# A change to a kernel

A Trainium2 kernel in Tile for eight cores. Each change is traced through the code before it is run; then its result is given, and at the end why.

## The inputs

From the reference program:

~~~python
D_MODEL = 1024
BATCH = 1
SEQ = 1024
DEPTH = 1
SB_HEADS = 8
SB_HEAD_DIM = D_MODEL // SB_HEADS
SB_WIDTH = SB_HEADS * SB_HEAD_DIM
SB_BLOCK = 128
HG_HEADS = 8
HG_KEY_DIM = 128
HG_VAL_DIM = D_MODEL // HG_HEADS
HG_KEY_WIDTH = HG_HEADS * HG_KEY_DIM
HG_VAL_WIDTH = HG_HEADS * HG_VAL_DIM
HG_CHUNK = 64
N_BRANCHES = 2
RMS_EPS = 1e-6
IN_WIDTHS = (SB_WIDTH, SB_WIDTH, SB_WIDTH, SB_WIDTH,
             HG_KEY_WIDTH, HG_KEY_WIDTH, HG_VAL_WIDTH, HG_VAL_WIDTH,
             N_BRANCHES * D_MODEL)
IN_WIDTH = sum(IN_WIDTHS)
kernel_name = "hybrid_stickbreak_hgrn2_gated"
_drawn_inputs = setup_float32
def setup_float32(seed: int = 0) -> dict:
    key = jax.random.key(0)
    ks = jax.random.split(key, 11)
    f32 = jnp.float32
    x = jax.random.normal(ks[0], (BATCH, SEQ, D_MODEL), f32)
    norm_g = 1.0 + 0.02 * jax.random.normal(ks[1], (DEPTH, D_MODEL), f32)
    w_in = jax.random.normal(ks[2], (DEPTH, D_MODEL, IN_WIDTH), f32) * D_MODEL ** -0.5
    b_gate = 0.1 * jax.random.normal(ks[3], (DEPTH, N_BRANCHES * D_MODEL), f32)
    lb_logits = 0.5 * jax.random.normal(ks[4], (DEPTH + 1, HG_HEADS, HG_KEY_DIM), f32)
    hg_norm_g = 1.0 + 0.02 * jax.random.normal(ks[5], (DEPTH, HG_HEADS, HG_VAL_DIM), f32)
    w_sb_proj = jax.random.normal(ks[6], (DEPTH, SB_WIDTH, D_MODEL), f32) * SB_WIDTH ** -0.5
    w_hg_proj = jax.random.normal(ks[7], (DEPTH, HG_VAL_WIDTH, D_MODEL), f32) * HG_VAL_WIDTH ** -0.5
    w_out = jax.random.normal(ks[8], (DEPTH, D_MODEL, D_MODEL), f32) * D_MODEL ** -0.5
    final_norm_g = 1.0 + 0.02 * jax.random.normal(ks[9], (D_MODEL,), f32)
    return {"x": x, "norm_g": norm_g, "w_in": w_in, "b_gate": b_gate, "lb_logits": lb_logits,
            "hg_norm_g": hg_norm_g, "w_sb_proj": w_sb_proj, "w_hg_proj": w_hg_proj,
            "w_out": w_out, "final_norm_g": final_norm_g}
def setup_float32(seed=0):
    import zlib
    import numpy as np
    out = dict(_drawn_inputs(seed))
    spreads = {}
    factors = {'norm_g': 4.786,
     'b_gate': 4.224,
     'lb_logits': 3.246,
     'hg_norm_g': 8.0,
     'final_norm_g': 2.849}
    for name, (base, spread) in spreads.items():
        noise = np.random.default_rng([zlib.crc32(name.encode()), seed]).standard_normal(out[name].shape)
        drawn = base * np.exp(spread * noise) if base else spread * noise
        out[name] = __import__('jax').numpy.asarray(drawn.astype(out[name].dtype))
    for name, factor in factors.items():
        out[name] = (out[name] * factor).astype(out[name].dtype)
    return out
def setup_inputs():
    return {k: jnp.asarray(v).astype(jnp.bfloat16) for k, v in setup_float32(0).items()}
~~~

## The kernel

This version passes the check below.

~~~python
import numpy as np
import ml_dtypes
from concourse import mybir, bass
from concourse.libnrt import get_dma_mask_from_physical, physical_to_logical_core_id
from concourse.kernels.custom_comms.operand import DstId, remote_transfer
F32 = mybir.dt.float32
BF = mybir.dt.bfloat16
U16 = mybir.dt.uint16
ALU = mybir.AluOpType
AF = mybir.ActivationFunctionType
PSUM = bass.MemoryType.PSUM
GROUP = [list(range(8))]
SCALE = 128.0 ** -0.5
EPS = 1e-6
NCH = 8
def input_shard_spec():
    return {}
def rank_dst(arm, r):
    lg = arm.logical - arm.logical % 8 + r
    for pnc in range(8):
        phys = (int(arm) // 8) * 8 + pnc
        if physical_to_logical_core_id(phys % 128, arm.node_id_4) == lg:
            return phys, DstId(rid=arm.pa.rid, pnc=pnc)
    raise AssertionError
def _consts():
    ident = np.eye(128, dtype=np.float32).astype(ml_dtypes.bfloat16)
    q = np.arange(128)
    neg = np.where(q[None, :] < q[:, None], 0.0, -1e30).astype(np.float32).astype(ml_dtypes.bfloat16)
    s = np.arange(128)[:, None]
    t = np.arange(128)[None, :]
    masks = [(s == t)]
    for h in (1, 2, 4, 8, 16, 32, 64):
        masks.append((s // (2 * h) == t // (2 * h)) & (s % (2 * h) < h) & (t % (2 * h) >= h))
    masks = np.stack(masks, axis=1).astype(np.uint16)
    return ident, neg, masks
def kernel(tc, ins, outs):
    nc = tc.nc
    V, S, T, P, SP = nc.vector, nc.scalar, nc.tensor, nc.gpsimd, nc.sync
    pid = SP.partition_id()
    x, w_in = ins["x"], ins["w_in"]
    ident_np, neg_np, masks_np = _consts()
    ident_d = nc.inline_tensor(ident_np, name="c_ident")
    neg_d = nc.inline_tensor(neg_np, name="c_neg")
    masks_d = nc.inline_tensor(masks_np, name="c_masks")
    with tc.sbuf_pool(name="sb", bufs=1) as sb, tc.sbuf_pool(name="wk", bufs=2) as wk, \
         tc.psum_pool(name="ps", bufs=2) as ps:
        ident = sb.tile([128, 128], BF, name="ident")
        xs = []
        for i in range(8):
            xi = sb.tile([128, 1024], BF, name=f"x{i}", tag=f"x{i}")
            xs.append(xi)
        small = sb.tile([16, 128], BF, name="small")
        wg = {}
        win = w_in[0].rearrange("(k p) c -> p k c", p=128)
        def load_group(g, name):
            t = sb.tile([128, 8, 128], BF, name=name)
            SP.dma_start(out=t[:], in_=win[:, :, bass.ds(pid * 128 + g * 1024, 128)])
            wg[name] = t
        def load_x(i):
            SP.dma_start(out=xs[i][:], in_=x[0, i * 128:(i + 1) * 128, :])
        load_x(0)
        S.dma_start(out=ident[:], in_=ident_d[:])
        S.dma_start(out=small[0:8, :], in_=ins["norm_g"][0].rearrange("(k p) -> k p", p=128))
        load_x(1)
        load_x(2)
        load_x(3)
        load_group(5, "wf")
        load_group(4, "whq")
        small2 = sb.tile([16, 128], BF, name="small2")
        SP.dma_start(out=small2[0:2, :], in_=ins["lb_logits"][:, bass.ds(pid, 1), :].rearrange("a b p -> (a b) p"))
        SP.dma_start(out=small2[2:4, :], in_=ins["b_gate"][0, bass.ds(pid * 256, 256)].rearrange("(k p) -> k p", p=128))
        SP.dma_start(out=small2[4:5, :], in_=ins["hg_norm_g"][0, bass.ds(pid, 1), :])
        load_x(4)
        load_group(0, "wq")
        load_x(5)
        load_group(1, "wk")
        load_x(6)
        load_x(7)
        masks = sb.tile([128, 8, 128], U16, name="masks")
        SP.dma_start(out=masks[:], in_=masks_d[:])
        neg = sb.tile([128, 128], BF, name="neg")
        SP.dma_start(out=neg[:], in_=neg_d[:])
        wvi = sb.tile([128, 8, 2, 128], BF, name="wvi", tag="w4a")
        SP.dma_start(out=wvi[:, :, 0, :], in_=win[:, :, bass.ds(pid * 128 + 2048, 128)])
        SP.dma_start(out=wvi[:, :, 1, :], in_=win[:, :, bass.ds(pid * 128 + 6144, 128)])
        load_group(7, "whz")
        load_group(3, "wz")
        wgate = sb.tile([128, 8, 256], BF, name="wgate", tag="w4b")
        SP.dma_start(out=wgate[:], in_=win[:, :, bass.ds(pid * 256 + 8192, 256)])
        xo = sb.tile([128, 1024], BF, name="xo", tag="x0")
        wproj = {}
        for nm in ("w_hg_proj", "w_sb_proj", "w_out"):
            t = sb.tile([128, 8, 1024], BF, name=nm)
            src = ins[nm][0].rearrange("(k p) c -> p k c", p=128)
            for hf in range(2):
                SP.dma_start(out=t[:, hf * 4:hf * 4 + 4], in_=src[:, hf * 4:hf * 4 + 4])
            wproj[nm] = t
        SP.dma_start(out=xo[:], in_=x[0, bass.ds(pid * 128, 128), :])
        gfin = sb.tile([128, 1024], BF, name="gfin", tag="x1")
        fg = ins["final_norm_g"]
        SP.dma_start(out=gfin[:], in_=fg[:].unsqueeze(0).broadcast_to([128, 1024]))
        warm = sb.tile([128, 512], BF, name="warm")
        V.memset(warm[:], 0.0)
        zero = sb.tile([128, 1], F32, name="zero")
        V.memset(zero[:], 0.0)
        wact = sb.tile([128, 1], F32, name="wact")
        S.activation(out=wact[:], in_=zero[:], func=AF.Sigmoid)
        nhalf = sb.tile([128, 8], F32, name="nhalf")
        P.memset(nhalf[:], -0.5)
        cols = sb.tile([128, 8], F32, name="cols")
        cols2 = sb.tile([128, 5], F32, name="cols2")
        lbt = sb.tile([128, 4], F32, name="lbt")
        def warm_up(n):
            wps = ps.tile([128, 512], F32, name="wps", tag="A")
            for i in range(n):
                T.matmul(wps[:], lhsT=warm[:, 0:128], rhs=warm[:], start=True, stop=True)
        def rsqrt_mean(out, sumsq, n, cnt):
            V.tensor_scalar(out=out, in0=sumsq, scalar1=1.0 / cnt, scalar2=EPS, op0=ALU.mult, op1=ALU.add)
            P.tensor_tensor(out=out, in0=out, in1=nhalf[:, 0:n], op=ALU.pow)
        hT = sb.tile([128, 8, 1024], BF, name="hT", tag="big")
        diags = []
        ss = sb.tile([128, 8, 4], F32, name="ss")
        def norm_tile(i):
            junk = wk.tile([128, 1024], BF, name="junk")
            S.activation(out=junk[:, 0:512], in_=xs[i][:, 0:512], func=AF.Square, accum_out=ss[:, i, 0:1])
            V.scalar_tensor_tensor(out=junk[:, 512:1024], in0=xs[i][:, 512:1024], scalar=1.0, in1=xs[i][:, 512:1024],
                                   op0=ALU.mult, op1=ALU.mult, accum_out=ss[:, i, 1:2])
            V.tensor_scalar(out=ss[:, i, 2:3], in0=ss[:, i, 0:1], scalar1=ss[:, i, 1:2], scalar2=1024.0 * EPS,
                            op0=ALU.add, op1=ALU.add)
            P.tensor_tensor(out=ss[:, i, 3:4], in0=ss[:, i, 2:3], in1=nhalf[:, 0:1], op=ALU.pow)
            dg = sb.tile([128, 128], BF, name=f"dg{i}")
            V.tensor_scalar(out=dg[:], in0=ident[:], scalar1=ss[:, i, 3:4], scalar2=32.0, op0=ALU.mult, op1=ALU.mult)
            diags.append(dg)
        def small_cols():
            cps = ps.tile([128, 512], F32, name="cps", tag="D")
            T.matmul(cps[:, 0:8], lhsT=small[0:8, :], rhs=ident[0:8, 0:8], start=True, stop=True)
            V.tensor_copy(out=cols[:, 0:8], in_=cps[:, 0:8])
        def small_cols2():
            cps = ps.tile([128, 512], F32, name="cps", tag="D")
            T.matmul(cps[:, 0:5], lhsT=small2[0:5, :], rhs=ident[0:5, 0:5], start=True, stop=True)
            V.tensor_copy(out=cols2[:], in_=cps[:, 0:5])
            V.tensor_tensor(out=lbt[:, 3:4], in0=cols2[:, 0:1], in1=cols2[:, 1:2], op=ALU.subtract)
            S.activation(out=lbt[:, 0:1], in_=lbt[:, 3:4], func=AF.Sigmoid)
            S.activation(out=lbt[:, 1:2], in_=lbt[:, 3:4], func=AF.Sigmoid, scale=-1.0)
            V.tensor_scalar(out=lbt[:, 2:3], in0=lbt[:, 1:2], scalar1=-1.0, scalar2=None, op0=ALU.mult)
        def transpose_half(hf):
            for k in range(8):
                tp = ps.tile([128, 512], F32, name="tp", tag="BCD"[k % 3])
                for i in range(4):
                    T.matmul(tp[:, i * 128:(i + 1) * 128], lhsT=xs[hf * 4 + i][:, k * 128:(k + 1) * 128],
                             rhs=diags[hf * 4 + i][:], start=True, stop=True)
                dst = hT[:, k, hf * 512:(hf + 1) * 512]
                if k % 2 == 0:
                    V.tensor_scalar(out=dst, in0=tp[:], scalar1=cols[:, k:k + 1], scalar2=None, op0=ALU.mult)
                else:
                    S.activation(out=dst, in_=tp[:], func=AF.Copy, scale=cols[:, k:k + 1])
        def proj(w, hf, c0=0):
            t = ps.tile([128, 512], F32, name="pj", tag="A")
            for k in range(8):
                T.matmul(t[:], lhsT=w[:, k, c0:c0 + 128], rhs=hT[:, k, hf * 512:(hf + 1) * 512],
                         start=(k == 0), stop=(k == 7))
            return t
        QK = [sb.tile([128, 2, 512], BF, name=f"QK{i}") for i in range(2)]
        Aa = [sb.tile([128, 512], F32, name=f"Aa{i}") for i in range(2)]
        Ab = [sb.tile([128, 256], F32, name=f"Ab{i}") for i in range(2)]
        def hg_fq(hf):
            t = proj(wg["wf"], hf)
            sig = wk.tile([128, 512], F32, name="sig")
            S.activation(out=sig[:], in_=t[:], func=AF.Sigmoid)
            P.tensor_scalar(out=Aa[hf][:], in0=sig[:], scalar1=lbt[:, 1:2], scalar2=lbt[:, 0:1], op0=ALU.mult, op1=ALU.add)
            V.tensor_scalar(out=QK[hf][:, 1], in0=sig[:], scalar1=lbt[:, 2:3], scalar2=lbt[:, 1:2], op0=ALU.mult, op1=ALU.add)
            t = proj(wg["whq"], hf)
            sg = wk.tile([128, 512], BF, name="sg")
            S.activation(out=sg[:], in_=t[:], func=AF.Sigmoid)
            V.tensor_tensor(out=QK[hf][:, 0], in0=t[:], in1=sg[:], op=ALU.mult)
        scf = [sb.tile([128, 4, 128], BF, name=f"scf{i}") for i in range(2)]
        for i in range(2):
            P.memset(scf[i][:], 0.0)
        def level_scores(hf, li):
            h = 0 if li == 0 else 2 ** (li - 1)
            t0 = 64 if h == 64 else 0
            t = ps.tile([128, 4, 128], F32, name="lv", tag="D")
            for c in range(4):
                o = c * 128
                T.matmul(t[:, c, t0:128], lhsT=QK[hf][:, 1, o:o + 128], rhs=QK[hf][:, 0, o + t0:o + 128], start=True, stop=True)
            if h < 32:
                V.copy_predicated(out=scf[hf][:], mask=masks[:, li, :].unsqueeze(1).broadcast_to([128, 4, 128]), data=t[:])
            else:
                for p0 in range(0, 128, 2 * h):
                    S.activation(out=scf[hf][p0:p0 + h, :, p0 + h:p0 + 2 * h], in_=t[p0:p0 + h, :, p0 + h:p0 + 2 * h], func=AF.Copy)
        cur, nxt = list(Aa), list(Ab)
        def level(hf, li):
            level_scores(hf, li)
            if li == 0:
                V.tensor_tensor(out=QK[hf][:, 0, :], in0=QK[hf][:, 0, :], in1=Aa[hf][:], op=ALU.mult)
                return
            h = 2 ** (li - 1)
            nb = 512 // (2 * h)
            a = cur[hf][:, 0:512 // h].rearrange("p (b two) -> p b two", two=2)
            q_r = QK[hf][:, 0, :].rearrange("p (b two h) -> p b two h", two=2, h=h)[:, :, 1, :]
            k_l = QK[hf][:, 1, :].rearrange("p (b two h) -> p b two h", two=2, h=h)[:, :, 0, :]
            V.tensor_tensor(out=q_r, in0=q_r, in1=a[:, :, 0:1].broadcast_to([128, nb, h]), op=ALU.mult)
            V.tensor_tensor(out=k_l, in0=k_l, in1=a[:, :, 1:2].broadcast_to([128, nb, h]), op=ALU.mult)
            V.tensor_tensor(out=nxt[hf][:, 0:nb], in0=a[:, :, 0], in1=a[:, :, 1], op=ALU.mult)
            cur[hf], nxt[hf] = nxt[hf], cur[hf]
        qT = sb.tile([128, 1024], BF, name="qT")
        kT = sb.tile([128, 1024], BF, name="kT")
        def sb_qk(hf):
            for nm, dst in (("wq", qT), ("wk", kT)):
                t = proj(wg[nm], hf)
                S.activation(out=dst[:, hf * 512:(hf + 1) * 512], in_=t[:], func=AF.Copy)
        warm_up(8)
        small_cols()
        warm_up(5)
        for i in range(4):
            norm_tile(i)
        transpose_half(0)
        small_cols2()
        hg_fq(0)
        for i in range(4, 8):
            norm_tile(i)
        sb_qk(0)
        transpose_half(1)
        hg_fq(1)
        for li in (0, 1):
            for hf in range(2):
                level(hf, li)
        sb_qk(1)
        vi = sb.tile([128, 8, 2, 128], BF, name="vi")
        for g in range(4):
            t = ps.tile([128, 2, 256], F32, name="pj", tag="A")
            for j in range(2):
                c = g * 2 + j
                for k in range(8):
                    T.matmul(t[:, j, :], lhsT=hT[:, k, c * 128:(c + 1) * 128], rhs=wvi[:, k].rearrange("p a b -> p (a b)"),
                             start=(k == 0), stop=(k == 7))
            S.activation(out=vi[:, g * 2:g * 2 + 2].rearrange("p a b c -> p a (b c)"), in_=t[:], func=AF.Copy)
        def a2a(dst, src, pat):
            with tc.collective(replica_groups=GROUP, shared_outs=[dst[:]], sems=1) as cc:
                (recv,) = cc.sems
                inc = cc.remote_dma_broadcast_einops(dst[:], src[:], remote_sem=recv, rearrange=pat)
                cc.wait_inc(recv, inc, acquire=[dst[:]])
        Sbf = sb.tile([128, 7, 128], BF, name="Sbf")
        S32 = sb.tile([128, 7, 128], F32, name="S32")
        KT = sb.tile([128, 8, 128], BF, name="KT")
        def hg_state():
            tp = ps.tile([128, 8, 128], BF, name="tpk", tag="C")
            for c in range(8):
                T.transpose(tp[:, c, :], QK[c // 4][:, 1, (c % 4) * 128:(c % 4 + 1) * 128], ident[:])
            S.activation(out=KT[:], in_=tp[:], func=AF.Copy)
            for g in range(2):
                t = ps.tile([128, 4, 128], F32, name="dS", tag="D")
                n = 4 if g == 0 else 3
                for j in range(n):
                    c = g * 4 + j
                    T.matmul(t[:, j, :], lhsT=KT[:, c, :], rhs=vi[:, c, 1, :], start=True, stop=True)
                for j in range(n):
                    c = g * 4 + j
                    if c == 0:
                        V.tensor_copy(out=S32[:, 0, :], in_=t[:, 0, :])
                    else:
                        V.scalar_tensor_tensor(out=S32[:, c, :], in0=S32[:, c - 1, :], scalar=cur[g][:, j:j + 1], in1=t[:, j, :],
                                               op0=ALU.mult, op1=ALU.add)
                    S.activation(out=Sbf[:, c, :], in_=S32[:, c, :], func=AF.Copy)
        oraw = sb.tile([128, 8, 128], BF, name="oraw", tag="x3")
        osb = sb.tile([128, 8, 128], BF, name="osb", tag="x7")
        def att_block(i):
            n = 128 * (i + 1)
            beta = wk.tile([128, 1024], BF, name="beta")
            om = wk.tile([128, 1024], F32, name="om")
            pb = wk.tile([128, 1026], BF, name="pb")
            ql = qT[:, i * 128:(i + 1) * 128]
            for c0 in range(0, n, 512):
                c1 = min(n, c0 + 512)
                z = ps.tile([128, 512], F32, name="z", tag="B")
                d0 = c1 if c1 < n else n - 128
                if d0 > c0:
                    T.matmul(z[:, 0:d0 - c0], lhsT=ql, rhs=kT[:, c0:d0], start=True, stop=True)
                if c1 == n:
                    T.matmul(z[:, d0 - c0:n - c0], lhsT=ql, rhs=kT[:, d0:n], start=True, stop=False)
                    T.matmul(z[:, d0 - c0:n - c0], lhsT=ident[:], rhs=neg[:], start=False, stop=True)
                S.activation(out=om[:, c0:c1], in_=z[:, 0:c1 - c0], func=AF.Sigmoid, scale=-SCALE)
                S.activation(out=beta[:, c0:c1], in_=z[:, 0:c1 - c0], func=AF.Sigmoid, scale=SCALE)
            V.memset(pb[:, n + 1:n + 2], 1.0)
            V.tensor_tensor_scan(out=pb[:, 1:n + 1][:, ::-1], data0=om[:, 0:n][:, ::-1],
                                 data1=zero[:, 0:1].broadcast_to([128, n]), initial=1.0, op0=ALU.mult, op1=ALU.add)
            V.tensor_tensor(out=beta[:, 0:n], in0=beta[:, 0:n], in1=pb[:, 2:n + 2], op=ALU.mult)
            tp = ps.tile([128, 8, 128], BF, name="tpw", tag="C")
            wT = wk.tile([128, 8, 128], BF, name="wT")
            for j in range(i + 1):
                T.transpose(tp[:, j, :], beta[:, j * 128:(j + 1) * 128], ident[:])
            S.activation(out=wT[:, 0:i + 1], in_=tp[:, 0:i + 1], func=AF.Copy)
            o = ps.tile([128, 128], F32, name="o", tag="D")
            for j in range(i + 1):
                T.matmul(o[:], lhsT=vi[:, j, 0, :], rhs=wT[:, j, :], start=(j == 0), stop=(j == i))
            S.activation(out=oraw[:, i, :], in_=o[:], func=AF.Copy)
        sz = sb.tile([128, 1024], BF, name="sz")
        shz = sb.tile([128, 1024], BF, name="shz")
        def silu_proj(w, dst, hf):
            t = proj(w, hf)
            sl = slice(hf * 512, hf * 512 + 512)
            sg = wk.tile([128, 512], BF, name="sg")
            S.activation(out=sg[:], in_=t[:], func=AF.Sigmoid)
            S.activation(out=dst[:, sl], in_=t[:], func=AF.Copy)
            V.tensor_tensor(out=dst[:, sl], in0=dst[:, sl], in1=sg[:], op=ALU.mult)
        for li, i in ((2, 7), (3, 6), (4, 5), (5, 4), (6, 3), (7, 2)):
            for hf in range(2):
                level(hf, li)
            att_block(i)
        hg_state()
        for i in (1, 0):
            att_block(i)
        gate = sb.tile([128, 8, 2, 128], BF, name="gate")
        gate_r = sb.tile([128, 8, 2, 128], BF, name="gate_r")
        for hv in range(2):
            for hf in range(2):
                t = proj(wgate, hf, hv * 128)
                S.activation(out=gate[:, hf * 4:hf * 4 + 4, hv, :], in_=t[:].rearrange("p (a b) -> p a b", b=128),
                             func=AF.Sigmoid, bias=cols2[:, 2 + hv:3 + hv])
        a2a(gate_r[:].rearrange("p r a b -> p r (a b)"), gate[:].rearrange("p r a b -> p r (a b)"), "R P S F -> S P R F")
        for hf in range(2):
            silu_proj(wg["whz"], shz, hf)
        hss = sb.tile([128, 8], F32, name="hss")
        hrs = sb.tile([128, 8], F32, name="hrs")
        on = sb.tile([128, 8, 128], BF, name="on")
        ohg = sb.tile([128, 8, 128], BF, name="ohg")
        for g in range(2):
            t = ps.tile([128, 4, 128], F32, name="ho", tag="D")
            for j in range(4):
                c = g * 4 + j
                T.matmul(t[:, j, :], lhsT=scf[g][:, j, :], rhs=vi[:, c, 1, :], start=True, stop=(c == 0))
                if c:
                    T.matmul(t[:, j, :], lhsT=QK[g][:, 0, j * 128:(j + 1) * 128], rhs=Sbf[:, c - 1, :], start=False, stop=True)
            for j in range(4):
                jk = wk.tile([128, 128], BF, name="jk")
                S.activation(out=jk[:], in_=t[:, j, :], func=AF.Square, accum_out=hss[:, g * 4 + j:g * 4 + j + 1])
            gs = slice(g * 4, g * 4 + 4)
            rsqrt_mean(hrs[:, gs], hss[:, gs], 4, 128.0)
            V.tensor_tensor(out=on[:, gs, :], in0=t[:], in1=hrs[:, gs].unsqueeze(2).broadcast_to([128, 4, 128]), op=ALU.mult)
            tp = ps.tile([128, 4, 128], BF, name="tpo", tag="C")
            for j in range(4):
                T.transpose(tp[:, j, :], on[:, g * 4 + j, :], ident[:])
            V.scalar_tensor_tensor(out=ohg[:, gs, :], in0=tp[:], scalar=cols2[:, 4:5],
                                   in1=shz[:].rearrange("p (c t) -> p c t", c=8)[:, gs, :], op0=ALU.mult, op1=ALU.mult)
        rhg = sb.tile([128, 8, 128], BF, name="rhg")
        a2a(rhg, ohg, "R P S F -> S P R F")
        for hf in (1, 0):
            silu_proj(wg["wz"], sz, hf)
        for hf in (1, 0):
            V.tensor_tensor(out=osb[:, hf * 4:hf * 4 + 4].rearrange("p a b -> p (a b)"),
                            in0=oraw[:, hf * 4:hf * 4 + 4].rearrange("p a b -> p (a b)"), in1=sz[:, hf * 512:hf * 512 + 512], op=ALU.mult)
        rsb = sb.tile([128, 8, 128], BF, name="rsb")
        a2a(rsb, osb, "R P S F -> S P R F")
        rsb = sb.tile([128, 8, 128], BF, name="rsb")
        a2a(rsb, osb, "R P S F -> S P R F")
        yT = sb.tile([128, 8, 128], BF, name="yT", tag="x4")
        y1 = sb.tile([128, 8, 128], BF, name="y1", tag="x5")
        y2 = sb.tile([128, 8, 128], BF, name="y2", tag="x6")
        for nm, r, y, g0 in (("w_hg_proj", rhg, y2, 4), ("w_sb_proj", rsb, y1, 0)):
            for g in range(2):
                t = ps.tile([128, 4, 128], F32, name="u", tag=(("C", "D"), ("A", "A"))[g0 == 0][g])
                for j in range(4):
                    c = g * 4 + j
                    for e in range(8):
                        T.matmul(t[:, j, :], lhsT=wproj[nm][:, e, c * 128:(c + 1) * 128], rhs=r[:, e, :],
                                 start=(e == 0), stop=(e == 7))
                gs = slice(g * 4, g * 4 + 4)
                gv = gate_r[:, g0 + g * 2:g0 + g * 2 + 2].rearrange("p a b c -> p (a b) c")
                V.tensor_tensor(out=y[:, gs, :], in0=t[:], in1=gv, op=ALU.mult)
        for g in range(2):
            gs = slice(g * 4, g * 4 + 4)
            V.tensor_tensor(out=yT[:, gs, :], in0=y1[:, gs, :], in1=y2[:, gs, :], op=ALU.add)
        res = sb.tile([128, 1024], F32, name="res", tag="w4a")
        rg = sb.tile([128, 1024], F32, name="rg", tag="w4b")
        fss = sb.tile([128, 6], F32, name="fss")
        pieces = [(0, 512), (512, 256), (768, 256)]
        for n, (c0, w) in enumerate(pieces):
            sl = slice(c0, c0 + w)
            t = ps.tile([128, 512], F32, name="pj", tag="B")
            for c in range(8):
                T.matmul(t[:, 0:w], lhsT=yT[:, c, :], rhs=wproj["w_out"][:, c, sl], start=(c == 0), stop=(c == 7))
            V.tensor_tensor(out=res[:, sl], in0=t[:, 0:w], in1=xo[:, sl], op=ALU.add)
            junk = wk.tile([128, 1024], BF, name="junk")
            S.activation(out=junk[:, 0:w], in_=res[:, sl], func=AF.Square, accum_out=fss[:, n:n + 1])
            V.tensor_tensor(out=rg[:, sl], in0=res[:, sl], in1=gfin[:, sl], op=ALU.mult)
            if n == 1:
                V.tensor_tensor(out=fss[:, 3:4], in0=fss[:, 0:1], in1=fss[:, 1:2], op=ALU.add)
        V.tensor_scalar(out=fss[:, 4:5], in0=fss[:, 3:4], scalar1=fss[:, 2:3], scalar2=1024.0 * EPS,
                        op0=ALU.add, op1=ALU.add)
        P.tensor_tensor(out=fss[:, 5:6], in0=fss[:, 4:5], in1=nhalf[:, 0:1], op=ALU.pow)
        fin = sb.tile([128, 1024], BF, name="fin", tag="x2")
        V.tensor_scalar(out=fin[:, 0:640], in0=rg[:, 0:640], scalar1=fss[:, 5:6], scalar2=32.0, op0=ALU.mult, op1=ALU.mult)
        V.tensor_scalar(out=fss[:, 4:5], in0=fss[:, 5:6], scalar1=32.0, scalar2=None, op0=ALU.mult)
        S.activation(out=fin[:, 640:1024], in_=rg[:, 640:1024], func=AF.Copy, scale=fss[:, 4:5])
        allo = sb.tile([128, 8, 1024], BF, name="allo", tag="big")
        P.memset(allo[:], 0.0)
        with tc.collective(replica_groups=GROUP, shared_outs=[allo[:]], sems=7) as cc:
            for arm in tc.SwitchCoreId([mybir.EngineType.Pool], n=128):
                me = arm.logical % 8
                phys, d = rank_dst(arm, 0)
                if me:
                    mask = get_dma_mask_from_physical(int(arm) % 128, phys % 128)
                    cc.remote_dma_fused([remote_transfer(dst_ids=[d], dma_engine_mask=mask, remote_sem=cc.sems[me - 1].sem,
                                                         src=fin[:], dst=allo[:, me])])
                else:
                    cc.wait_entry_barrier(synchronizes=[allo[:]])
                    for r in (1, 4, 2, 5, 3, 6, 7):
                        phys, d = rank_dst(arm, r)
                        mask = get_dma_mask_from_physical(phys % 128, int(arm) % 128)
                        cc.wait_inc(cc.sems[r - 1], bin(mask).count("1"), acquire=[allo[:, r]])
        SP.dma_start(out=outs[0][0, 0:128, :], in_=fin[:])
        for n, r in enumerate((1, 4, 2, 5, 3, 6, 7)):
            (SP, S)[n % 2].dma_start(out=outs[0][0, r * 128:(r + 1) * 128, :], in_=allo[:, r, :])
~~~

## The check

Each version is built for the chip and then run in the instruction-level simulator with its race detector on. The run must end, and the outputs must be finite and agree with the reference within bounds. A version can fail by a data race, a semaphore race, a deadlock, NaN or inf, wrong values, a read of memory that it has not written, or a refusal by the build. The simulator fills memory that was never written with NaN and refuses most reads of bytes that still belong to an earlier tile. Tile gives a tile its slot at its first write; tiles of one tag take their slots in the order in which the code first writes them, while other ready work may be reordered; a deadlock over slots is found when the kernel is built.

## Change 1, to the kernel above

~~~diff
--- before.py
+++ after.py
@@ -53,7 +53,7 @@
         wg = {}
         win = w_in[0].rearrange("(k p) c -> p k c", p=128)
         def load_group(g, name):
-            t = sb.tile([128, 8, 128], BF, name=name)
+            t = sb.tile([128, 8, 128], BF, name=name, tag=name)
             SP.dma_start(out=t[:], in_=win[:, :, bass.ds(pid * 128 + g * 1024, 128)])
             wg[name] = t
         def load_x(i):
@@ -227,14 +227,6 @@
                 level(hf, li)
         sb_qk(1)
         vi = sb.tile([128, 8, 2, 128], BF, name="vi")
-        for g in range(4):
-            t = ps.tile([128, 2, 256], F32, name="pj", tag="A")
-            for j in range(2):
-                c = g * 2 + j
-                for k in range(8):
-                    T.matmul(t[:, j, :], lhsT=hT[:, k, c * 128:(c + 1) * 128], rhs=wvi[:, k].rearrange("p a b -> p (a b)"),
-                             start=(k == 0), stop=(k == 7))
-            S.activation(out=vi[:, g * 2:g * 2 + 2].rearrange("p a b c -> p a (b c)"), in_=t[:], func=AF.Copy)
         def a2a(dst, src, pat):
             with tc.collective(replica_groups=GROUP, shared_outs=[dst[:]], sems=1) as cc:
                 (recv,) = cc.sems
@@ -303,23 +295,31 @@
             S.activation(out=sg[:], in_=t[:], func=AF.Sigmoid)
             S.activation(out=dst[:, sl], in_=t[:], func=AF.Copy)
             V.tensor_tensor(out=dst[:, sl], in0=dst[:, sl], in1=sg[:], op=ALU.mult)
-        for li, i in ((2, 7), (3, 6), (4, 5), (5, 4), (6, 3), (7, 2)):
+        def lv2(li):
             for hf in range(2):
                 level(hf, li)
-            att_block(i)
+        lv2(2)
+        att_block(7)
+        lv2(3)
+        for g in range(4):
+            t = ps.tile([128, 2, 256], F32, name="pj", tag="A")
+            for j in range(2):
+                c = g * 2 + j
+                for k in range(8):
+                    T.matmul(t[:, j, :], lhsT=hT[:, k, c * 128:(c + 1) * 128], rhs=wvi[:, k].rearrange("p a b -> p (a b)"),
+                             start=(k == 0), stop=(k == 7))
+            S.activation(out=vi[:, g * 2:g * 2 + 2].rearrange("p a b c -> p a (b c)"), in_=t[:], func=AF.Copy)
+        lv2(4)
+        att_block(6)
+        lv2(5)
+        att_block(5)
+        lv2(6)
+        lv2(7)
         hg_state()
-        for i in (1, 0):
-            att_block(i)
-        gate = sb.tile([128, 8, 2, 128], BF, name="gate")
-        gate_r = sb.tile([128, 8, 2, 128], BF, name="gate_r")
-        for hv in range(2):
-            for hf in range(2):
-                t = proj(wgate, hf, hv * 128)
-                S.activation(out=gate[:, hf * 4:hf * 4 + 4, hv, :], in_=t[:].rearrange("p (a b) -> p a b", b=128),
-                             func=AF.Sigmoid, bias=cols2[:, 2 + hv:3 + hv])
-        a2a(gate_r[:].rearrange("p r a b -> p r (a b)"), gate[:].rearrange("p r a b -> p r (a b)"), "R P S F -> S P R F")
+        att_block(4)
         for hf in range(2):
             silu_proj(wg["whz"], shz, hf)
+        att_block(3)
         hss = sb.tile([128, 8], F32, name="hss")
         hrs = sb.tile([128, 8], F32, name="hrs")
         on = sb.tile([128, 8, 128], BF, name="on")
@@ -342,17 +342,35 @@
                 T.transpose(tp[:, j, :], on[:, g * 4 + j, :], ident[:])
             V.scalar_tensor_tensor(out=ohg[:, gs, :], in0=tp[:], scalar=cols2[:, 4:5],
                                    in1=shz[:].rearrange("p (c t) -> p c t", c=8)[:, gs, :], op0=ALU.mult, op1=ALU.mult)
-        rhg = sb.tile([128, 8, 128], BF, name="rhg")
-        a2a(rhg, ohg, "R P S F -> S P R F")
+        att_block(2)
+        att_block(1)
+        att_block(0)
+        gate = sb.tile([128, 8, 2, 128], BF, name="gate")
+        gate_r = sb.tile([128, 8, 2, 128], BF, name="gate_r")
+        for hv in range(2):
+            for hf in range(2):
+                t = proj(wgate, hf, hv * 128)
+                S.activation(out=gate[:, hf * 4:hf * 4 + 4, hv, :], in_=t[:].rearrange("p (a b) -> p a b", b=128),
+                             func=AF.Sigmoid, bias=cols2[:, 2 + hv:3 + hv])
+        a2a(gate_r[:].rearrange("p r a b -> p r (a b)"), gate[:].rearrange("p r a b -> p r (a b)"), "R P S F -> S P R F")
         for hf in (1, 0):
             silu_proj(wg["wz"], sz, hf)
         for hf in (1, 0):
             V.tensor_tensor(out=osb[:, hf * 4:hf * 4 + 4].rearrange("p a b -> p (a b)"),
                             in0=oraw[:, hf * 4:hf * 4 + 4].rearrange("p a b -> p (a b)"), in1=sz[:, hf * 512:hf * 512 + 512], op=ALU.mult)
+        rhg = sb.tile([128, 8, 128], BF, name="rhg")
+        a2a(rhg, ohg, "R P S F -> S P R F")
         rsb = sb.tile([128, 8, 128], BF, name="rsb")
         a2a(rsb, osb, "R P S F -> S P R F")
         rsb = sb.tile([128, 8, 128], BF, name="rsb")
         a2a(rsb, osb, "R P S F -> S P R F")
+        land = {}
+        for r, tag in ((1, "wf"), (2, "whq"), (3, "wq"), (4, "wk"), (5, "whz")):
+            land[r] = sb.tile([128, 1024], BF, name=f"land{r}", tag=tag)
+        l67 = sb.tile([128, 2, 1024], BF, name="land67", tag="w4a")
+        land[6], land[7] = l67[:, 0], l67[:, 1]
+        for r in (1, 2, 3, 4, 6, 7, 5):
+            P.memset(land[r][:], 0.0)
         yT = sb.tile([128, 8, 128], BF, name="yT", tag="x4")
         y1 = sb.tile([128, 8, 128], BF, name="y1", tag="x5")
         y2 = sb.tile([128, 8, 128], BF, name="y2", tag="x6")
@@ -370,8 +388,8 @@
         for g in range(2):
             gs = slice(g * 4, g * 4 + 4)
             V.tensor_tensor(out=yT[:, gs, :], in0=y1[:, gs, :], in1=y2[:, gs, :], op=ALU.add)
-        res = sb.tile([128, 1024], F32, name="res", tag="w4a")
-        rg = sb.tile([128, 1024], F32, name="rg", tag="w4b")
+        rr = sb.tile([128, 2, 1024], F32, name="rr", tag="big")
+        res, rg = rr[:, 0], rr[:, 1]
         fss = sb.tile([128, 6], F32, name="fss")
         pieces = [(0, 512), (512, 256), (768, 256)]
         for n, (c0, w) in enumerate(pieces):
@@ -392,22 +410,20 @@
         V.tensor_scalar(out=fin[:, 0:640], in0=rg[:, 0:640], scalar1=fss[:, 5:6], scalar2=32.0, op0=ALU.mult, op1=ALU.mult)
         V.tensor_scalar(out=fss[:, 4:5], in0=fss[:, 5:6], scalar1=32.0, scalar2=None, op0=ALU.mult)
         S.activation(out=fin[:, 640:1024], in_=rg[:, 640:1024], func=AF.Copy, scale=fss[:, 4:5])
-        allo = sb.tile([128, 8, 1024], BF, name="allo", tag="big")
-        P.memset(allo[:], 0.0)
-        with tc.collective(replica_groups=GROUP, shared_outs=[allo[:]], sems=7) as cc:
+        with tc.collective(replica_groups=GROUP, shared_outs=[land[r][:] for r in range(1, 6)] + [l67[:]], sems=7) as cc:
             for arm in tc.SwitchCoreId([mybir.EngineType.Pool], n=128):
                 me = arm.logical % 8
                 phys, d = rank_dst(arm, 0)
                 if me:
                     mask = get_dma_mask_from_physical(int(arm) % 128, phys % 128)
                     cc.remote_dma_fused([remote_transfer(dst_ids=[d], dma_engine_mask=mask, remote_sem=cc.sems[me - 1].sem,
-                                                         src=fin[:], dst=allo[:, me])])
+                                                         src=fin[:], dst=land[me][:])])
                 else:
-                    cc.wait_entry_barrier(synchronizes=[allo[:]])
+                    cc.wait_entry_barrier(synchronizes=[land[r][:] for r in range(1, 8)])
                     for r in (1, 4, 2, 5, 3, 6, 7):
                         phys, d = rank_dst(arm, r)
                         mask = get_dma_mask_from_physical(phys % 128, int(arm) % 128)
-                        cc.wait_inc(cc.sems[r - 1], bin(mask).count("1"), acquire=[allo[:, r]])
+                        cc.wait_inc(cc.sems[r - 1], bin(mask).count("1"), acquire=[land[r][:]])
         SP.dma_start(out=outs[0][0, 0:128, :], in_=fin[:])
         for n, r in enumerate((1, 4, 2, 5, 3, 6, 7)):
-            (SP, S)[n % 2].dma_start(out=outs[0][0, r * 128:(r + 1) * 128, :], in_=allo[:, r, :])
+            (SP, S)[n % 2].dma_start(out=outs[0][0, r * 128:(r + 1) * 128, :], in_=land[r][:])
~~~

### Trace

1. The hunks, in order.
   - `load_group`: adds `tag=name`, giving tags wf, whq, wq, wk, whz, wz, each 8*128*2 = 2048 B per partition.
   - The `vi` loop is removed from behind `sb_qk(1)`; the line `vi = sb.tile(...)` stays.
   - The level/attention loop becomes `lv2` calls and `att_block` calls, with the `vi` loop between `lv2(3)` and `lv2(4)`. `hg_state` follows `lv2(7)`. The gate block and its `a2a` leave this place; `att_block(4)` and `att_block(3)` surround the `whz` silu.
   - `att_block(2)`, `(1)`, `(0)`, then gate and its `a2a`, come after the `ohg` loop; `a2a(rhg, ohg, ...)` moves behind the `osb` multiplies.
   - New `land` tiles on tags wf, whq, wq, wk, whz and `l67` on w4a, with Pool memsets.
   - `res` and `rg` become views of `rr` on tag big.
   - `allo` disappears; the last collective and the output DMAs use `land`.

2. Tags of `load_group`. Are two tiles now forced into one slot early? Each of the six names occurs once among the loads, so each tag has one tile until the `land` tiles. No load waits on another load through these tags. This closes on the six calls, groups 5, 4, 0, 1, 7, 3.

3. The moved `vi` loop: who writes `vi`, and who reads it first? The only writer is `S.activation(out=vi[:, g * 2:g * 2 + 2]..., in_=t[:], func=AF.Copy)`: g=0 writes chunks 0 and 1, g=1 chunks 2 and 3, g=3 chunks 6 and 7. The readers are `att_block` (`lhsT=vi[:, j, 0, :]`), `hg_state` (`rhs=vi[:, c, 1, :]`) and the `ho` loop (`rhs=vi[:, c, 1, :]`).

   The new sequence is `lv2(2)`, `att_block(7)`, `lv2(3)`, the four trips of the `vi` loop, `lv2(4)`, `att_block(6)`. Does `att_block(7)` reach `vi` before the loop does? With i = 7, n = 1024. The z pieces are columns 0 to 512 and 512 to 1024, reading `qT` and `kT`, both written by `sb_qk`. Then the scan, the multiply and eight transposes into `tpw` run, and after `wT` comes `for j in range(i + 1): T.matmul(o[:], lhsT=vi[:, j, 0, :], rhs=wT[:, j, :], start=(j == 0), stop=(j == i))`. Trip j=0 reads `vi[:, 0, 0, :]`, j=4 reads `vi[:, 4, 0, :]`, j=7 reads `vi[:, 7, 0, :]`.

   No line before this call writes any of them. The body of `att_block` is not touched by the diff, so the product is not split off or deferred.

4. Could scheduling put the writes first? Dependencies follow the order in which the code issues accesses. A read issued ahead of a write to the same bytes makes the write wait for the read, not the reverse. The `vi` activations are issued after the eight matmuls, so they come behind them on any schedule. The tile also gets its slot only at its first write, so at `att_block(7)` the tile `vi` has never been written and has no settled bytes. In the earlier order the same read was covered, because the loop stood ahead of every `att_block`. The finding is a read of never-written memory, on all eight cores. If the read were let through, NaN fill would enter `o` and then `oraw[:, 7, :]`.

5. The other `vi` readers. `att_block(6)`, `(5)`, `(4)` down to `(0)`, `hg_state` and `ho` all stand after the loop. For i=6 the reads are chunks 0 to 6, all written by trips g=0 to 3. Only `att_block(7)` is exposed.

6. The level order and `hg_state`. `lv2` runs li = 2, 3, 4, 5, 6, 7 in that order, both halves each, so `cur[hf]` swaps exactly as before. `hg_state` reads `cur[g][:, j:j + 1]` and `QK[..][:, 1]` after `lv2(7)`, with h = 64 and nb = 4 columns, so `cur` holds four products for j 0 to 3. `scf`, `Sbf` and `shz` are each written ahead of the `ho` loop. That closes.

7. `oraw` and the exchanges. The `osb` multiplies read all eight rows of `oraw`; blocks 7 to 0 have all been called by then. `gate` and `gate_r` are filled and exchanged before the `u` loop reads `gate_r`; `rhg` is exchanged before it too. `ohg` is complete before `a2a(rhg, ohg, ...)`. `hT` is still read by the gate and `wz` projections, and the next tile on tag big, `rr`, is first written much later, in the output projection. All these reads have earlier writers.

8. The `land` tiles. `land1` takes 1024*2 = 2048 B, equal to `wf`; `l67` takes 2*1024*2 = 4096 B, equal to `wvi` (8*2*128*2). The last reads are `wf` and `whq` in `hg_fq(1)`, `wq` and `wk` in `sb_qk(1)`, `whz` in its silu and `wvi` in the moved loop. All precede the memsets in code order, so each release can be met and no wait runs backwards. The Pool memset is on SBUF, which that engine may write.

   `land[6]` is an access pattern, so `land[6][:]` slices a pattern; `dst[:]` in `a2a` already slices the rearranged `gate_r` pattern. Each of the seven regions is zeroed before the collective, and every `r` from 1 to 7 has an entry.

9. `rr`. It takes 2*1024*4 = 8192 B in the 16384 B slot of `hT`. `res = rr[:, 0]` is written over pieces 0 to 512, 512 to 768 and 768 to 1024, and `rg` the same; both are read after each piece or at the end. Vector and Scalar use in SBUF is unchanged. That closes.

10. The last collective. Senders `me` = 1 to 7 use `cc.sems[me - 1]`, and core 0 waits on `cc.sems[r - 1]` for the same mask's bit count, one semaphore per sender, acquiring `land[r][:]`. For me=1 the destination is `land[1]`, for me=4 `land[4]`, for me=7 `land[7]`, inside `l67`, which `shared_outs` names whole. The output DMAs read the acquired regions. Whether the builder accepts `synchronizes` with halves of `l67` is not shown by the printed lines, so nothing rests on it.

11. Weighing. The one fault found is in step 3: `att_block(7)` consumes eight chunks of `vi` before any instruction writes that tile, certain on every schedule and on every core. The checks on slots, the semaphores and `rr` close. The first sign is expected to be the rejection of a read of unwritten memory; a build refusal or NaN would be a second form of the same fault.

Verdict before the run: it reads memory that it has not written, or goes out of bounds (chance of passing: 3 in 100).

### Result

The version read memory that it had not written, or went out of bounds.

~~~text
concourse.bass_interp.WorkerFailure: Worker process crashed during simulation: 1 (exit code 1), 2 (exit code 1), 3 (exit code 1), 4 (exit code 1), 5 (exit code 1), 6 (exit code 1), 7 (exit code 1), 8 (exit code 1)
Worker 1 raised RuntimeError: Attempt to read data for sbuf tensor vi_487 (id: 71) accessed memory that's uninitialized
(The other workers' errors are in this exception's `raised`, and on stderr.)
~~~

## Trying a fix

Step 3 of the trace found this fault. Worker 1's line names `vi_487` (id 71), the tile `vi` that `att_block(7)` reads before its first write; the first line lists workers 1 to 8. The repair must put the `vi` loop ahead of every `att_block`.

~~~diff
--- before.py
+++ after.py
@@ -300,6 +300,4 @@
                 level(hf, li)
         lv2(2)
-        att_block(7)
-        lv2(3)
         for g in range(4):
             t = ps.tile([128, 2, 256], F32, name="pj", tag="A")
@@ -310,4 +308,6 @@
                              start=(k == 0), stop=(k == 7))
             S.activation(out=vi[:, g * 2:g * 2 + 2].rearrange("p a b c -> p a (b c)"), in_=t[:], func=AF.Copy)
+        att_block(7)
+        lv2(3)
         lv2(4)
         att_block(6)
~~~

The four trips now write all eight chunks of `vi` before `att_block(7)` reads them, and the levels keep their order 2 to 7. The patch adds no tile and no tag. What remains is what the first fault may hide: `synchronizes` with two halves of `l67`, the `land` slots, and the reordered exchanges. Their code order holds, and every `land` region is cleared before the collective, so passing is likely. Chance of passing: 86 in 100.

The patched version passed the check.

The run confirms that the order "`lv2(2)`, `vi` loop, `att_block(7)`, `lv2(3)`" passes; the patched version was not run on a chip. The patch cures the fault and gives up the scores of block 7 ahead of the loop. "must put the `vi` loop ahead of every `att_block`" is too strong: within `att_block`, only the products that read `lhsT=vi[:, j, 0, :]` have to follow the writes of `vi`. No other place needs mending.

## Why change 1 failed

The deciding rule is the check's stated one, that memory may not be read before it is written; dependencies follow code order, so a later write waits for the read and never supplies it. Before the change, the `vi` loop ran ahead of every `att_block`. A chip would be harmed: the matmuls would multiply whatever bytes lay in that slot, and row 7 of `oraw` would be wrong.

The trace in hindsight. The forecast before the run of change 1 was right. Step 3 decided it, and step 4 adds that no schedule could save it. Recounted and found to hold: n = 1024 for i = 7, two z pieces, 2048 B for `land1` and `wf`, 4096 B for `l67` and `wvi`, 8192 B for `rr` in a 16384 B slot, four products in `cur` after h = 64. Step 10 left open whether the builder accepts `synchronizes` with halves of `l67`; the patched version keeps those lines and passed, so that doubt is settled for the build and the simulator. No second fault showed.

To carry over. When a producer loop is moved later among calls to helper functions, expand each helper called before its new place and check that none reads the tile the loop fills.
